# A change to a kernel

A Trainium2 kernel in raw Bass. Each change is traced through the code before it is run; then its result is given, and at the end why.

## The inputs

From the reference program:

~~~python
D_MODEL = 1024
BATCH = 1
SEQ = 512
DEPTH = 2
DEC_BATCH = 8
DEC_SEQ = 4
PAST_LEN = 2048
PAGE_SIZE = 128
N_A_LAYERS = DEPTH // 2
N_B_LAYERS = DEPTH - N_A_LAYERS
DN_HEADS = 6
DN_DK = 128
DN_DV = 128
DN_QK_W = DN_HEADS * DN_DK
DN_V_W = DN_HEADS * DN_DV
CONV_W = 4
CONV_CH = 2 * DN_QK_W + DN_V_W
DELTA_CHUNK = 64
MLA_HEADS = 6
Q_LORA = 384
KV_LORA = 256
QK_NOPE = 128
QK_ROPE = 64
V_HEAD = 128
MLA_SCALE = (QK_NOPE + QK_ROPE) ** -0.5
ROPE_THETA = 10000.0
Q_BLOCK = 128
MEM_TOKENS = 256
MEM_HEADS = 4
MEM_HD = 64
MEM_W = MEM_HEADS * MEM_HD
N_GROUPS = 4
EXP_PER_GROUP = 8
N_EXPERTS = N_GROUPS * EXP_PER_GROUP
TOP_K = 2
EXPERT_FF = 256
EPS = 1e-6
IN_A = CONV_CH + DN_V_W + 2 * DN_HEADS + MEM_W
OUT_A = DN_V_W + MEM_W
IN_B = Q_LORA + MEM_W
OUT_B = MLA_HEADS * V_HEAD + MEM_W
kernel_name = "yoco_gdn_mla_hmoe_decode_step"
F32 = jnp.float32
~~~

The reference program's inputs, by name, type and shape:

~~~text
x_prompt: float32 [1, 512, 1024]
x_sample: float32 [8, 4, 1024]
mem_prompt: float32 [1, 256, 1024]
state_delta: float32 [1, 8, 6, 128, 128]
cache_conv: float32 [1, 8, 3, 2304]
cache_kv_latent: float32 [160, 128, 256]
cache_k_rope: float32 [160, 128, 64]
cache_mem_k: float32 [2, 8, 256, 4, 64]
cache_mem_v: float32 [2, 8, 256, 4, 64]
page_table: int32 [8, 16]
g_mix: float32 [2, 1024]
g_ffn: float32 [2, 1024]
g_final: float32 [1024]
w_in_a: float32 [1, 1024, 3340]
conv_w: float32 [1, 4, 2304]
a_log: float32 [1, 6]
dt_bias: float32 [1, 6]
g_onorm: float32 [1, 128]
w_out_a: float32 [1, 1024, 1024]
g_kv_in: float32 [1024]
w_dkv: float32 [1024, 320]
g_kv_latent: float32 [256]
w_uk: float32 [256, 6, 128]
w_uv: float32 [256, 6, 128]
w_in_b: float32 [1, 1024, 640]
g_q: float32 [1, 384]
w_uq: float32 [1, 384, 1152]
w_out_b: float32 [1, 1024, 1024]
g_mem: float32 [2, 1024]
w_mem_k: float32 [2, 1024, 256]
w_mem_v: float32 [2, 1024, 256]
w_router_group: float32 [2, 1024, 4]
b_router_group: float32 [2, 4]
w_router_expert: float32 [2, 1024, 32]
b_router_expert: float32 [2, 32]
w_exp_gate: float32 [2, 32, 1024, 256]
w_exp_up: float32 [2, 32, 1024, 256]
w_exp_down: float32 [2, 32, 256, 1024]
~~~

## The kernel

This version passes the check below. Parts that the changes do not touch are left out, as marked.

~~~python
import itertools
from contextlib import ExitStack
import numpy as np
import concourse.bass as bass
from concourse import mybir
P = 128
F32 = mybir.dt.float32
I32 = mybir.dt.int32
U32 = mybir.dt.uint32
ALU = mybir.AluOpType
ACT = mybir.ActivationFunctionType
AX = mybir.AxisListType.X
D = 1024
DJ = D // P
SEQ, DB, DS = 512, 8, 4
NS = DB * DS
T = SEQ + NS
NC_P = SEQ // P
# ... lines 19 to 23 left out
QL, KL, RP = 384, 256, 64
NE, NG, EPG, FF = 32, 4, 8, 256
SLOTS = 64
EPS = 1e-6
BIG = 1e30
PAST = 2048
PAGE = 128
# ... lines 31 to 36 stand in the diff
    i, j = np.arange(P)[:, None], np.arange(P)[None, :]
    parts = {}
    parts["ident"] = (i == j)
    parts["upper"] = (i <= j)
    parts["lower_big"] = np.where(i > j, 0.0, BIG)
    parts["upper_neg"] = np.where(i <= j, 0.0, -BIG)
# ... lines 43 to 56 left out
    for name, f in (("cos", np.cos), ("sin", np.sin)):
        a = np.zeros((NCH * P, RP // 2), np.float32)
        a[:T] = f(ang)
        parts[name] = a.reshape(NCH, P, RP // 2).transpose(1, 0, 2).reshape(P, -1)
    parts["experts"] = np.broadcast_to(np.arange(NE)[None, :], (P, NE))
# ... lines 62 to 68 stand in the diff
    hq = np.arange(P)[:, None, None] % DS
    bb, tt = np.arange(DB)[None, :, None], np.arange(NS)[None, None, :]
    parts["new_keys"] = np.where((tt // DS == bb) & (tt % DS <= hq), 0.0, -BIG).reshape(P, -1)
    parts["same_row"] = (i % 32 == j % 32)
    parts["eighth"] = np.arange(P)[:, None] % 8
# ... lines 74 to 78 left out
    return at, np.ascontiguousarray(np.concatenate([np.asarray(a, np.float32) for a in parts.values()], 1))
# ... lines 80 to 82 left out
        self.eng, self.sem, self.n = eng, sem, 0
# ... lines 84 to 87 left out
def wait_after(eng, sem, value):
    if value > 0:
        eng.wait_ge(sem, value)
def build(nc, I, O, debug=()):
    ctx = ExitStack()
    with ctx:
# ... lines 94 to 96 left out
        def sem(name):
            s = nc.alloc_semaphore(name=name)
            stage_sems.append(s)
            return s
# ... lines 101 to 104 left out
        pp = [ctx.enter_context(nc.psum_tensor(f"pp{i}", [P, 1024], F32)) for i in range(4)]
        V, S, TE, G = nc.vector, nc.scalar, nc.tensor, nc.gpsimd
        consts = sb("consts", [P, CONSTS.shape[1]])
        def const(name):
            at, n = CONST_AT[name]
            return consts[:, at:at + n]
        ident, ones = const("ident"), const("ones")
        def bc(ap, axis, n):
            a = ap.unsqueeze(axis)
            shape = list(a.shape)
            shape[axis] = n
            return a.to_broadcast(shape)
# ... lines 117 to 128 left out
        def load(eng, slot, name, *pairs):
            for dst, src in pairs:
                eng.dma_start(dst, src).then_inc(s_ring[slot], 16)
# ... lines 132 to 137 left out
        def slot3(slot, n, j=DJ):
# ... lines 139 to 163 left out
        class Norm:
            def __init__(self, tag, src, rows, gain_to, where, kept_rows=None, sums=None):
# ... lines 166 to 173 left out
                self.squares, self.dve, self.root, self.scaled, self.turned, self.kept = (
                    sem(f"{tag}_{m}") for m in ("squares", "dve", "root", "scaled", "turned", "kept"))
# ... lines 176 to 194 left out
            def scale(self, dve, c):
                r = self.rows[c]
                if c >= self.nb:
                    dve.wait_ge(self.turned, c - self.nb + 1)
                V.tensor_scalar(self.xn[:r, c % self.nb, :], self.src[:r, c, :], self.ss[:r, c:c + 1], None, ALU.mult).then_inc(self.scaled, 1)
            def keep(self, dve, c):
                r = self.rows[c]
                dve.wait_ge(self.turned, c + 1)
                for g, dst in self.gain_to:
                    V.tensor_tensor(dst[:, :, offset(c):offset(c) + r], pp[c % 2][:].rearrange("p (j t) -> p j t", j=DJ)[:, :, :r],
                                    bc(gains[:, g, :], 2, r), ALU.mult).then_inc(self.kept, 1)
# ... lines 206 to 247 left out
        xs = nc.dram_tensor("normed_rows", (T, D), F32, kind="Internal").ap()
        ys = nc.dram_tensor("expert_rows", ((NE + OVER) * SLOTS, D), F32, kind="Internal").ap()
        over_rows = nc.dram_tensor("over_table", (P, 1), I32, kind="Internal").ap()
        over_tok = nc.dram_tensor("over_tokens", (OVER, SLOTS), I32, kind="Internal").ap()
# ... lines 252 to 270 left out
        s_mm, s_ev, s_tr, s_k, s_st, s_k0 = (sem(f"memkv_{m}") for m in ("product", "kept", "turned", "keys", "stored", "router_zeros"))
        with nc.Block() as block:
            @block.sync
            def _(sp):
# ... lines 275 to 299 left out
                for n in range(4):
                    l, m = divmod(n, 2)
                    sp.wait_ge(s_ev, n + 1)
                    for k, o in ((0, "mem_k_prompt"), (1, "mem_v_prompt")):
                        sp.dma_start(O[o][l, 0].rearrange("m h d -> m (h d)")[m * P:(m + 1) * P, :],
                                     kv[:, n, k * MEM:(k + 1) * MEM]).then_inc(s_st, 16)
                sp.wait_ge(s_st, 16 * 8)
# ... lines 307 to 398 left out
        IN = ctx.enter_context(ExitStack())
# ... lines 400 to 407 left out
        zero = sb("zero_rows", [SLOTS, D // 4], where=IN)
# ... lines 409 to 411 left out
        with nc.Block() as block:
            s_c, s_mm, s_raw, s_ch, s_sum, s_silu, s_tail, s_tr, s_tok, s_free, s_z, s_zk, s_st, s_zero, s_zrow, s_sq = (
                sem(f"in_{m}") for m in ("cache", "product", "raw", "chain", "summed", "silu", "tail", "turned", "rows", "slot_free", "z", "z_kept", "stored", "zeroed", "zero_row", "squares"))
            @block.sync
            def _(sp):
                sp.dma_start(cache_in[:], I["cache_conv"][0].rearrange("b r c -> (b r) c")).then_inc(s_c, 16)
                sp.wait_ge(s_zrow, 1)
                for q in range(4):
                    sp.dma_start(ys[NE * SLOTS:, q * 256:(q + 1) * 256].rearrange("(j s) d -> s j d", s=SLOTS), bc(zero[:], 1, OVER)).then_inc(s_st, 16)
# ... lines 421 to 430 stand in the diff
            @block.tensor
            def _(pe):
                def turn(n):
                    pe.wait_ge(s_silu, 2 * (n + 1))
# ... lines 435 to 441 left out
                for n in range(NT):
# ... lines 443 to 456 left out
                    if ct == 5:
                        pe.wait_ge(s_mm, n + 1)
                        pe.sem_inc(s_free, 1)
# ... lines 460 to 463 left out
                for c, r in enumerate(ROWS):
# ... lines 465 to 472 left out
                    ins.then_inc(s_z, 1)
# ... lines 474 to 479 left out
                ins.then_inc(s_z, 1)
                for pr in range(2):
# ... lines 482 to 485 left out
                    ins.then_inc(s_z, 1)
            @block.vector
            def _(dve):
# ... lines 489 to 492 left out
                for n in range(NT):
# ... lines 494 to 504 left out
                    dve.sem_inc(s_raw, 1)
# ... lines 506 to 517 left out
                dve.wait_ge(s_z, NCH + 1)
# ... lines 519 to 521 left out
                for pr in range(2):
                    dve.wait_ge(s_z, NCH + 2 + pr)
                    chain(V.tensor_copy(all_tokens(qmT[:, pr, :]), halves(pp[1 - pr])))
            @block.scalar
            def _(act):
# ... lines 527 to 552 left out
                for c, r in enumerate(ROWS):
                    act.wait_ge(s_z, c + 1)
# ... lines 555 to 580 left out
        with ExitStack() as cx:
# ... lines 582 to 584 left out
            s_a, s_d, s_t, s_k, s_g, s_n = (sem(f"prep_{m}") for m in ("act", "dve", "turned", "kept", "sums", "scaled"))
# ... lines 586 to 666 left out
        def delta_chunk(tag, c, r):
# ... lines 668 to 670 left out
            W = DN_H * r
# ... lines 672 to 675 left out
            s_pe, s_d, s_a, s_g = (sem(f"{tag}_{m}") for m in ("pe", "dve", "act", "pool"))
            return levels, upper, lower, tk, W, heads, ph, s_pe, s_d, s_a, s_g
        def delta_solve(tag, c, r, pe_tail, dve_tail, act_tail, sync_tail, pool_tail):
            levels, upper, lower, tk, W, heads, ph, s_pe, s_d, s_a, s_g = delta_chunk(tag, c, r)
# ... lines 680 to 790 left out
        with nc.Block() as block:
            @block.tensor
            def _(pe):
                def step(g, kind, c, lv=0):
# ... lines 795 to 876 left out
            def _(act):
                act.wait_ge(s_gs, 1)
                squares_at = itertools.count()
                def step(g, kind, c, lv=0):
                    at, xt, gt = (group(t[c % 2], g) for t in (AT2, XT2, GT2))
                    if kind == "ga":
                        act.wait_ge(d_G[g], c + 1)
                        act.activation(group(A, g), group(A, g), ACT.Exp, scale=-1.0).then_inc(d_exp[g], 1)
                        act.activation(gt, gt, ACT.Exp).then_inc(d_exp[g], 1)
                    elif kind == "at":
                        act.wait_ge(d_fill[g], NTH[kind, c])
                        act.activation(at, bank(0, g), ACT.Copy).then_inc(d_free[g], 1)
                    elif kind == "inv":
                        act.wait_ge(d_inv[g], NL * c + lv + 1)
                        if lv < NL - 1:
                            act.activation(group(X, g), bank(2, g), ACT.Copy).then_inc(d_X[g], 1)
                        act.activation(xt, bank(3, g), ACT.Copy).then_inc(d_XT[g], 1)
                    elif kind == "w":
                        act.wait_ge(d_fill[g], NTH[kind, c])
                        act.activation(group(w_rows, g), bank(0, g), ACT.Copy, scale=-1.0).then_inc(d_free[g], 1)
                    elif kind == "err":
                        act.wait_ge(d_fill[g], NTH[kind, c])
                        act.activation(group(e_rows, g), bank(0, g), ACT.Copy).then_inc(d_free[g], 1)
                    elif kind == "upd":
                        act.wait_ge(d_free[g], NTH["out", c])
                        for i in range(GH):
                            h = GH * g + i
                            wait_after(act, s_sq, next(squares_at))
                            act.activation(o_junk[:], rows_o[:, c, h * P:(h + 1) * P], ACT.Square, accum_out=gs[:, c, h:h + 1]).then_inc(s_sq, 1)
                both_lanes(step)
            @block.vector
            def _(dve):
# ... lines 909 to 911 left out
                def step(g, kind, c, lv=0):
                    d = chain[g]
                    hg = slice(GH * g, GH * (g + 1))
                    gt, xt, at = (group(t[c % 2], g) for t in (GT2, XT2, AT2))
                    A_, X_, Y_ = (group(t, g) for t in (A, X, Y))
                    b0 = bank(0, g)
                    orow = rows_o[:, c, GH * g * P:GH * (g + 1) * P].rearrange("p (h d) -> p h d", h=GH)
                    if kind == "off":
                        dve.wait_ge(d_off[g], NL * c + lv + 1)
                        V.copy_predicated(group(step_of[lv], g), level[lv], bank(1, g)).then_inc(d_Z[g], 1)
                        return
                    if kind == "init":
                        dve.wait_ge(d_A[g], c + 1)
                        wait_after(dve, d_off[g], NL * c)
                        d(V.tensor_tensor(X_, A_, masks["level1"], ALU.mult))
                        V.tensor_tensor(X_, X_, masks["ident"], ALU.add).then_inc(d_X0[g], 1)
                        dve.wait_ge(d_free[g], NTH["at", c])
                        d(V.tensor_tensor(xt, at, masks["level1T"], ALU.mult))
                        V.tensor_tensor(xt, xt, masks["ident"], ALU.add).then_inc(d_XT0[g], 1)
                        return
                    if kind in ("ga", "gb", "gc", "read", "out", "upd"):
                        dve.wait_ge(d_fill[g], NTH[kind, c])
                    if kind == "ga":
                        V.tensor_tensor(Y_, b0, bc(G_[:, c, hg], 2, P), ALU.subtract).then_inc(d_free[g], 1)
                        dve.wait_ge(d_free[g], NTH[kind, c])
                        d(V.scalar_tensor_tensor(A_, Y_, 0.0, masks["lower_big"], ALU.max, ALU.add))
                        V.scalar_tensor_tensor(gt, Y_, 0.0, masks["upper_neg"], ALU.min, ALU.add).then_inc(d_G[g], 1)
                    elif kind == "gb":
                        dve.wait_ge(d_exp[g], 2 * c + 1)
                        V.tensor_tensor(A_, A_, b0, ALU.mult).then_inc(d_free[g], 1)
                        dve.wait_ge(d_free[g], NTH[kind, c])
                        V.scalar_tensor_tensor(A_, A_, -1.0, bc(beta[:, c, hg], 2, P), ALU.mult, ALU.mult).then_inc(d_A[g], 1)
                    elif kind == "gc":
                        dve.wait_ge(d_exp[g], 2 * c + 2)
                        V.tensor_tensor(gt, gt, b0, ALU.mult).then_inc(d_free[g], 1)
                    elif kind == "read":
                        V.tensor_tensor(orow, b0, bc(eG[:, c, hg], 2, P), ALU.mult).then_inc(d_free[g], 1)
                    elif kind == "out":
                        V.tensor_tensor(orow, orow, b0, ALU.add).then_inc(d_free[g], 1)
                    elif kind == "upd":
                        for i in range(GH):
                            h = GH * g + i
                            ins = V.scalar_tensor_tensor(state[:, h, :], state[:, h, :], dec[:, c, h:h + 1], b0[:, i, :], ALU.mult, ALU.add)
                        ins.then_inc(d_free[g], 1)
# ... lines 956 to 968 left out
        def s_sync(sp, s_pe, s_d, s_a, s_g, n_lv):
            sp.dma_start(O["state_delta_prompt"][0, 0].rearrange("h k v -> k h v"), state[:]).then_inc(s_state, 16)
            B = 12 + 3 * n_lv
# ... lines 972 to 984 left out
        def store_s(sp, h, s_d, B):
            sp.wait_ge(s_d, B + 4 * (h + 1))
            sp.dma_start(O["state_delta_sample"][0, :, h].rearrange("b k v -> k b v"), sS[h % SB]).then_inc(s_sout[h % SB], 16)
        def s_pe_tail(pe, s_pe, s_d, s_a, s_g, n_lv):
            B = 12 + 3 * n_lv
            def first(h):
                k, o = h % 2, (h % 2) * 512
# ... lines 992 to 998 stand in the diff
                        TE.matmul(pp[2][NS:2 * NS, o:o + P], XT[0:NS, h, 0:NS], Vb[0:NS, h, :], start=False, stop=False)
                ins.then_inc(s_first, 1)
# ... lines 1001 to 1006 stand in the diff
                ins.then_inc(s_second, 1)
            pe.wait_ge(s_g, 3)
            first(0)
            for h in range(DN_H):
# ... lines 1011 to 1027 left out
        def s_pool_tail(pool, s_g):
# ... lines 1029 to 1031 left out
            for h in range(DN_H):
# ... lines 1033 to 1035 left out
                G.tensor_tensor(qwm[:, k, :, 0:NS], bc(qkT[:, h, SEQ:T], 1, DB), rowm, ALU.mult).then_inc(s_qw, 1)
                G.tensor_tensor(qwm[:, k, :, NS:2 * NS], bc(wts[:, h, :], 1, DB), rowm, ALU.mult).then_inc(s_qw, 1)
                if h >= 2:
                    pool.wait_ge(s_second, h - 1)
                G.tensor_tensor(km[k], bc(Kd[0:NS, h, :], 1, DB), bc(const("col_of")[0:NS, :], 2, P), ALU.mult).then_inc(s_km, 1)
# ... lines 1041 to 1057 left out
        with nc.Block() as block:
            s_a, s_d, s_g, s_t, s_k = (sem(f"gate_{m}") for m in ("act", "dve", "gated", "turned", "kept"))
            @block.scalar
            def _(act):
                act.wait_ge(s_d, 1)
                act.activation(gs[:], gs[:], ACT.Sqrt).then_inc(s_a, 1)
                for n in range(DN_H):
                    act.wait_ge(s_t, n + 1)
                    act.activation(mergedT[:, n, 0:SEQ], pp[n % 2][:, 0:SEQ], ACT.Copy)
                    act.activation(mergedT[:, n, SEQ:T], pp[n % 2][:, 512:512 + NS], ACT.Copy).then_inc(s_k, 1)
            @block.vector
            def _(dve):
                d = Chain(dve, s_d)
                d(V.tensor_scalar(gs[:], gs[:], 1.0 / P, EPS, ALU.mult, ALU.add))
                dve.wait_ge(s_a, 1)
# ... lines 1073 to 1079 left out
            def _(pe):
                for n in range(DN_H):
# ... lines 1082 to 1086 left out
                    TE.transpose(pp[n % 2][:, 512:512 + NS], rows_o[0:NS, NC_P, n * P:(n + 1) * P], ident[0:NS, 0:NS]).then_inc(s_t, 1)
        def memory_attention(l, qmT, mkc, mvc, KT, pr, prT, Zq, stat):
            s_in, s_s, s_m, s_x, s_p, s_t, s_e, s_o, s_k, s_kt, s_kk, s_z, s_d = (
                sem(f"mem{l}_{m}") for m in ("cache_in", "scores", "max", "exp", "probs", "turned", "turned_kept", "out", "merged",
                                             "keys_turned", "keys_kept", "queries", "dve"))
            scale = MHD ** -0.5
            with nc.Block() as block:
                @block.sync
                def _(sp):
                    for dst, src in ((mkc, I["cache_mem_k"]), (mvc, I["cache_mem_v"])):
                        for m in range(2):
                            sp.dma_start(dst[:, :, m, :], src[l].rearrange("b m h d -> m b (h d)")[m * P:(m + 1) * P]).then_inc(s_in, 16)
                @block.tensor
                def _(pe):
                    def scores(c):
                        if c == NC_P:
                            pe.wait_ge(s_kk, 4)
                            pe.wait_ge(s_z, 1)
# ... lines 1105 to 1117 left out
                    def turn(c):
# ... lines 1119 to 1126 left out
                        ins.then_inc(s_t, 1)
# ... lines 1128 to 1168 left out
                def _(act):
                    def exp(c):
                        act.wait_ge(s_m, c + 1)
                        act.wait_ge(s_s, c + 1)
                        if c >= 2:
                            act.wait_ge(s_t, c - 1)
# ... lines 1175 to 1180 left out
                    for c in range(NCH):
# ... lines 1182 to 1184 left out
                        act.wait_ge(s_t, c + 1)
# ... lines 1186 to 1195 left out
                def _(dve):
                    d = Chain(dve, s_d)
                    def maxima(c):
# ... lines 1199 to 1202 left out
                        dve.sem_inc(s_m, 1)
# ... lines 1204 to 1222 left out
                    ins.then_inc(s_z, 1)
# ... lines 1224 to 1290 left out
        DEEP = 5
        STEP = 2 * DEEP
        def experts(l, halves, prefetch=None):
            ME = ExitStack()
            with ME:
                def mb(name, shape, dt=F32):
                    return sb(f"{name}{l}", shape, dt, where=ME)
# ... lines 1298 to 1303 left out
                        got.append(v if len(shape) == 2 else v.rearrange("p (a b) -> p a b", a=shape[1]))
                        at += n
                    return got
                xn = mb("scaled_rows", [P, NCH, D])
                lg = mb("logits", [P, NCH, NG + NE])
# ... lines 1309 to 1314 stand in the diff
                n_i = mb("n_over_int", [P, 1], I32)
                gw = I["w_exp_gate"][l].rearrange("e (p j) n -> e p (j n)", p=P)
                uw = I["w_exp_up"][l].rearrange("e (p j) n -> e p (j n)", p=P)
                dw = I["w_exp_down"][l].rearrange("e (p j) n -> e p (j n)", p=P)
                class Lane:
                    def __init__(self, tag, deep, two, outs, row_step):
# ... lines 1321 to 1324 left out
                        self.st = [sem(f"{tag}_stored{k}") for k in range(outs)]
                        self.turned, self.gu, self.sg, self.h, self.ht, self.hT, self.xT, self.dn, self.y, self.order = (
                            sem(f"{tag}_{m}") for m in ("turned", "gate_up", "silu", "hidden", "hidden_turned", "hidden_T", "tile_T", "down", "out", "order"))
                main = Lane(f"moe{l}", DEEP, 2, DEEP, 16)
                over = Lane(f"over{l}", 1, 1, 1, 16 * SLOTS)
# ... lines 1330 to 1350 left out
                s_lg, s_xs = sem(f"route{l}_logits"), sem(f"route{l}_rows_stored")
                norm_transposed(f"normf{l}", x, ROWS, [(G_FFN + l, uT)], kept_rows=xn, sync_extra=weights_in_ring, on_chunk=chunk_logits, sums=x_sums,
                                rows_out=xs, rows_stored=s_xs)
                route_at = itertools.accumulate([0, 160, 160, 160, 160, 288, 60])
                oh1, oh2, rank, w2, tb, sc = (kept[:, o:o + n * k].rearrange("p (a b) -> p a b", a=n) for o, n, k in zip(
# ... lines 1356 to 1362 stand in the diff
                steps = {}
                def choose(dve, d):
                    gb4 = small[:, 12 + 36 * l:48 + 36 * l]
                    d(V.tensor_scalar(real, const("rows"), float(NS), None, ALU.is_lt))
# ... lines 1367 to 1392 left out
                        d(V.tensor_tensor(on, oh, bc(const("token"), 2, NE), ALU.mult))
# ... lines 1394 to 1396 left out
                    dve.wait_ge(s_r, 1)
                    for k, (oh, r, hot) in enumerate(((oh1, r1, hot1), (oh2, r2, hot2))):
                        d(V.tensor_tensor(w2, oh, pp[0][:, 0:NE * NCH].rearrange("p (c n) -> p c n", n=NE), ALU.mult))
                        d(V.tensor_reduce(r, w2, AX, ALU.add))
                        d(V.tensor_tensor(hot, bc(const("slots"), 1, NCH), bc(r, 2, SLOTS), ALU.is_equal))
                        steps[f"slots{k}"] = d.n
# ... lines 1403 to 1409 stand in the diff
                    for c in range(NC_P):
                        ins = TE.matmul(pp[0][:, NE * (c + 1):NE * NCH].rearrange("p (c n) -> p c n", n=NE), ones, bc(w1[:, c, :], 1, NC_P - c),
                                        start=False, stop=(c == NC_P - 1))
                    for c in range(NCH):
                        ins = TE.matmul(pp[1][:, 0:NE], ones, w1[:, c, :], start=(c == 0), stop=(c == NCH - 1))
                    ins.then_inc(s_r, 1)
# ... lines 1416 to 1419 left out
                    ins.then_inc(s_r, 1)
                def gate_exps(act):
                    act.wait_ge(s_d, steps["gates"])
                    act.activation(ge2, ge2, ACT.Exp).then_inc(s_a, 1)
                    act.activation(t, t, ACT.Exp).then_inc(s_a, 1)
                def make_gates(dve, d):
                    dve.wait_ge(s_a, 2)
# ... lines 1427 to 1446 left out
                    d(V.tensor_tensor(tmp, sel, const("experts"), ALU.mult))
# ... lines 1448 to 1451 left out
                    d(V.tensor_scalar(A, const("experts"), float(SLOTS), None, ALU.mult))
# ... lines 1453 to 1464 left out
                xg = xn[0:SLOTS, 0:DEEP, :]
                bufs = in_uT(*[[P, DJ, SLOTS]] * 2, *[[P, P]] * 4, *[[P, 2, SLOTS]] * 2, *[[P, D // 2]] * DEEP)
                xT, sg, hh, hT = (bufs[2 * n:2 * n + 2] for n in range(4))
                yr = bufs[8:]
                def credits(pe, dve, act, s):
                    if pe is not None:
                        pe.sem_inc(s.turned, s.deep)
                        pe.sem_inc(s.dn, s.deep)
                        pe.sem_inc(s.gu, s.deep)
                    if dve is not None:
                        dve.sem_inc(s.h, s.two)
                        dve.sem_inc(s.xT, 1)
# ... lines 1477 to 1484 stand in the diff
                    sp.wait_ge(s.dn, e + 1)
                    fetch_down(sp, s, k % s.deep, expert)
                def turn(pe, s, e, k, n):
                    pe.wait_ge(s.x[k % s.deep], s.row_step * (n + 1))
                    pe.wait_ge(s.xT, e + 1)
                    xv = xg[:, k % s.deep, :].rearrange("t (p j) -> t j p", j=DJ)
                    pe.sem_inc(s.order, 1)
                    for j in range(DJ):
                        ins = TE.transpose(pp[3][:, j * SLOTS:(j + 1) * SLOTS], xv[:, j, :], ident[:SLOTS, :SLOTS])
                    ins.then_inc(s.turned, 1)
# ... lines 1495 to 1507 left out
                def turn_hidden(pe, s, e, k):
# ... lines 1509 to 1511 left out
                    pe.sem_inc(s.order, 1)
# ... lines 1513 to 1523 left out
                def keep_tile(dve, s, e, k):
                    b = k % s.two
                    dve.wait_ge(s.turned, e + 1 + s.deep)
# ... lines 1527 to 1533 left out
                def keep_hidden(dve, s, e, k):
                    b = k % s.two
                    dve.wait_ge(s.ht, e + 1)
                    V.tensor_copy(hT[b][:], pp[1][:, 0:2 * SLOTS].rearrange("p (j t) -> p j t", j=2)).then_inc(s.hT, 1)
                def silu(act, s, e, k):
                    b = k % s.two
# ... lines 1540 to 1550 stand in the diff
                with nc.Block() as block:
                    @block.vector
                    def _(dve):
                        def step(e, k, last=False):
                            keep_hidden(dve, main, e - 1, (k - 1) % STEP)
                            if not last:
                                keep_tile(dve, main, e + 1, (k + 1) % STEP)
                            hidden(dve, main, e, k)
# ... lines 1559 to 1578 left out
                    def _(sp):
                        loops = (NE - DEEP) // STEP
                        with sp.Fori(0, loops) as i:
                            for k in range(DEEP, DEEP + STEP):
                                e = i * STEP + k
                                fetch(sp, main, e, k % STEP, bass.ds(e, 1))
                        for e in range(DEEP + loops * STEP, NE):
                            fetch(sp, main, e, e % STEP, slice(e, e + 1))
                        sp.wait_ge(s_d, steps["over"])
                        sp.dma_start(over_rows, over_i[:]).then_inc(s_z, 16)
# ... lines 1589 to 1599 stand in the diff
                    def _(pe):
                        def step(e, k, n, n_last, n_next):
                            gate_up(pe, main, e, k, n, 0)
                            turn_hidden(pe, main, e - 1, (k - 1) % STEP)
                            if n_next is not None:
                                turn(pe, main, e + 1, (k + 1) % STEP, n_next)
                            gate_up(pe, main, e, k, n, 1)
                            down(pe, main, e - 1, (k - 1) % STEP, n_last)
# ... lines 1608 to 1613 left out
                        with pe.Fori(0, loops) as i:
                            for k in range(1, 1 + STEP):
                                step(i * STEP + k, k % STEP, i * 2 + k // DEEP, i * 2 + (k - 1) // DEEP, i * 2 + (k + 1) // DEEP)
                        for e in rest:
                            step(e, e % STEP, e // DEEP, (e - 1) // DEEP, (e + 1) // DEEP if e + 1 < NE else None)
                        turn_hidden(pe, main, NE - 1, (NE - 1) % STEP)
# ... lines 1620 to 1639 stand in the diff
                        return (yr[1 + 2 * k][:, 0:NCH * SLOTS].rearrange("p (c n) -> p c n", c=NCH),
                                yr[2 + 2 * k][:, 0:NCH * (OVER + 1)].rearrange("p (c n) -> p c n", c=NCH))
                    def count(eng):
                        return eng.value_load(n_i[0:1, 0:1], min_val=0, max_val=OVER)
                    @block.sync
                    def _(sp):
                        n = count(sp)
                        with sp.If(n > 0):
                            sp.wait_ge(s_ot, 3)
                            sp.dma_start(over_tok, over_tok_i[:]).then_inc(s_z, 16)
                            sp.wait_ge(s_z, 32)
                            with sp.Fori(0, n) as j:
                                expert = sp.value_load(over_rows[bass.ds(j, 1), 0:1], min_val=0, max_val=NE - 1)
                                sp.wait_ge(over.turned, j + 1)
                                fetch(sp, over, j, 0, bass.ds(expert, 1))
                                for r in range(SLOTS):
                                    token = sp.value_load(over_tok[bass.ds(j, 1), r:r + 1], min_val=0, max_val=T - 1)
                                    sp.dma_start(xg[r:r + 1, 0, :], xs[bass.ds(token, 1), :]).then_inc(over.x[0], 16)
                    @block.tensor
                    def _(pe):
                        n = count(pe)
                        credits(pe, None, None, over)
                        with pe.If(n > 0):
                            pe.wait_ge(s_ot, 1)
# ... lines 1664 to 1667 left out
                            ins.then_inc(s_ot, 1)
# ... lines 1669 to 1675 left out
                    def _(dve):
                        n = count(dve)
                        credits(None, dve, None, over)
                        with dve.If(n > 0):
                            d = Chain(dve, s_od)
                            for k, p in enumerate((p1, p2)):
# ... lines 1682 to 1684 left out
                                d(V.scalar_tensor_tensor(lt, t, -float(SLOTS), p, ALU.mult, ALU.add))
                                d(V.tensor_scalar(lt, lt, float(1 - SLOTS * (NE - 1)), None, ALU.add))
                                d(V.tensor_tensor(hot, bc(const("slots"), 1, NCH), bc(lt, 2, SLOTS), ALU.is_equal))
                                d(V.tensor_tensor(tile[:, :, 0:OVER], tile[:, :, 0:OVER], tile[:, :, 1:OVER + 1], ALU.subtract))
# ... lines 1689 to 1695 stand in the diff
                                keep_hidden(dve, over, j, 0)
                    @block.scalar
# ... lines 1698 to 1707 stand in the diff
                s_y, s_c = [sem(f"gather{l}_{n}") for n in range(2 * NCH)], sem(f"combine{l}")
                s_sq = sem(f"x_squares{l}")
                combined.append(s_c)
                with nc.Block() as block:
# ... lines 1712 to 1721 left out
                    def _(pool):
                        for n in range(2 * NCH):
                            c, k = divmod(n, 2)
                            r = ROWS[c]
                            pool.indirect_dma_start(parts[n][:r, :], None, ys, bass.IndirectOffsetOnAxis(idx[:r, c, 2 + k:3 + k], 0)).then_inc(s_y[n], 16)
# ... lines 1727 to 1736 left out
        W_KV = KL + RP
# ... lines 1738 to 1775 left out
        with ExitStack() as cx:
# ... lines 1777 to 1780 left out
            tmp = sb("rope_tmp", [P, NCH, RP // 2], where=cx)
            st = sb("rms1", [P, 2, NCH], where=cx)
# ... lines 1783 to 1786 left out
            s_w, s_m, s_q, s_d, s_a, s_c, s_t, s_k, s_st, s_v, s_qm, s_i = (
                sem(f"kv_{m}") for m in ("weights", "product", "cq_product", "dve", "act", "copied", "turned", "kept", "stored", "uv", "queries", "small"))
            with nc.Block() as block:
                @block.sync
                def _(sp):
# ... lines 1792 to 1799 left out
                    sp.dma_start(O["kv_latent_prompt"][0].rearrange("(c p) n -> p c n", p=P), c_tok[:, 0:NC_P, :]).then_inc(s_st, 16)
                    sp.dma_start(O["kv_latent_sample"].rearrange("b t n -> (b t) n"), c_tok[0:NS, NC_P, :]).then_inc(s_st, 16)
                    sp.dma_start(O["k_rope_prompt"][0].rearrange("(c p) n -> p c n", p=P), kr_tok[:, 0:NC_P, :]).then_inc(s_st, 16)
                    sp.dma_start(O["k_rope_sample"].rearrange("b t n -> (b t) n"), kr_tok[0:NS, NC_P, :]).then_inc(s_st, 16)
                    sp.wait_ge(s_st, 64)
# ... lines 1805 to 1889 left out
        with ExitStack() as cx:
# ... lines 1891 to 1895 left out
            s_w, s_n, s_nk, s_r, s_rk, s_d, s_u, s_uk, s_l, s_lk, s_t, s_tk = (
# ... lines 1897 to 1995 left out
        with ExitStack() as cx:
            pr = [sb(f"pr{k}", [P, SEQ], where=cx) for k in range(2)]
            prT = [sb(f"prT{k}", [P, NC_P, P], where=cx) for k in range(2)]
            st = sb("attn_stat", [P, 4, DN_H * NC_P], where=cx)
            units = [(h, i) for h in range(DN_H) for i in range(NC_P)]
            s_s, s_m, s_x, s_p, s_t, s_e, s_o, s_k, s_d = (sem(f"attn_{m}") for m in ("scores", "max", "exp", "probs", "turned", "turned_kept", "out", "kept", "dve"))
            with nc.Block() as block:
# ... lines 2003 to 2063 left out
                def keep(dve, n):
                    h, i = units[n]
                    dve.wait_ge(s_o, n + 1)
                    o = (n % 2) * 512
                    V.tensor_copy(q_latT[:, h, :, i * P:(i + 1) * P], pp[2][:, o:o + 2 * P].rearrange("p (a t) -> p a t", a=2)).then_inc(s_k, 1)
# ... lines 2069 to 2097 left out
        with ExitStack() as cx:
# ... lines 2099 to 2102 left out
            st = sb("samples_stat", [P, 7, DB], where=cx)
# ... lines 2104 to 2108 left out
            outs = [ring[k][:, E8 * W_KV:E8 * W_KV + DB // 2 * KL].rearrange("p (i c) -> p i c", c=KL) for k in range(2)]
# ... lines 2110 to 2122 left out
            with nc.Block() as block:
# ... lines 2124 to 2209 left out
                def _(act):
                    def keep(b, groups):
                        for g in groups:
                            n = b * NGR + g
                            act.wait_ge(s_tr, n + 1)
                            if g == 0 and b >= 1:
                                act.wait_ge(s_s, b)
                            _, m, dst = group(b, g)
                            act.activation(dst, key_bank[n % NKB][0:m, :], ACT.Copy).then_inc(s_ea, 1)
# ... lines 2219 to 2235 left out
                def _(dve):
                    d = Chain(dve, s_d)
                    def keep(b, groups):
                        for g in groups:
                            n = b * NGR + g
                            dve.wait_ge(s_tr, n + 1)
                            if g == 1 and b >= 1:
                                dve.wait_ge(s_s, b)
                            _, m, dst = group(b, g)
                            V.tensor_copy(dst, key_bank[n % NKB][0:m, :]).then_inc(s_ed, 1)
# ... lines 2246 to 2328 left out
        with ExitStack() as cx:
# ... lines 2330 to 2332 left out
            s_g, s_r, s_d, s_y, s_o = (sem(f"final_{m}") for m in ("gain", "root", "dve", "rows", "stored"))
# ... lines 2334 to 2381 left out
~~~

## The check

Each version is built for the chip and then run in the instruction-level simulator with its race detector on. The run must end, and the outputs must be finite and agree with the reference within bounds. A version can fail by a data race, a semaphore race, a deadlock, NaN or inf, wrong values, a read of memory that it has not written, or a refusal by the build. The simulator fills memory that was never written with NaN and refuses most reads of bytes that still belong to an earlier tile. The race detector takes semaphore waits and drains, with what follows from them, as order. Queue order serves between TensorE's matmuls and transposes, except in the row-tile case below; on another engine it does not order a compute instruction's write after an earlier compute instruction's read, whatever the distance. It also counts as data races, when nothing orders them, two engines on one PSUM bank and 32-partition quadrant, reads included; two matmuls from different row tiles of one tiling mode into one bank and quadrant; and two Pool instructions in which different Q7 cores both read or both write the same 16 partitions, the cores being counted from each operand's start partition. A wait on an engine's compute instruction covers its earlier compute instructions. Most reads of SBUF or PSUM bytes last written under another tensor's name are refused, padding included.

## Change 1, to the kernel above

~~~diff
--- before.py
+++ after.py
@@ -31,6 +31,8 @@
 NPG = PAST // PAGE
 MLA_SCALE = (P + RP) ** -0.5
 OVER = 2 * T // SLOTS
+NO_ROW = 1024
+NO_OUT = 8192
 ROWS = [P] * NC_P + [NS]
 LEVELS = [1, 2, 4, 8, 16, 32, 64]
 def shape_constants():
@@ -62,7 +64,9 @@
     parts["rows"] = np.arange(P)[:, None]
     parts["slots"] = np.broadcast_to(np.arange(SLOTS)[None, :] + 1, (P, SLOTS))
     token = np.arange(P)[:, None] + P * np.arange(NCH)[None, :]
-    parts["token"] = np.where(token < T, token, 0)
+    parts["token"] = np.where(token < T, token - NO_ROW, 0)
+    parts["slot"] = np.arange(P)[:, None] % SLOTS
+    parts["half_row"] = 2 * (np.arange(P)[:, None] % SLOTS) + np.arange(P)[:, None] // SLOTS - NO_OUT
     parts["over_at"] = np.broadcast_to(SLOTS * (NE + np.arange(OVER + 1))[None, :], (P, OVER + 1))
     parts["first_of_4"] = np.broadcast_to(NG - np.arange(NG)[None, :], (P, NG))
     parts["first_of_32"] = np.broadcast_to(NE - np.arange(NE)[None, :], (P, NE))
@@ -421,10 +425,12 @@
                 for n, (slot, name, a, b) in enumerate((((0, "v", 1536, Z0)), (1, "z", Z0, R0), (0, "rest", R0, R0 + NR))):
                     sp.wait_ge(s_free, n + 1)
                     load(sp, slot, name, (slot3(slot, b - a), w_in[:, :, a:b]))
+                for q in range(4):
+                    sp.dma_start(ys[0:NE * SLOTS, q * 256:(q + 1) * 256].rearrange("(j s) d -> s j d", s=SLOTS), bc(zero[:], 1, NE)).then_inc(s_st, 16)
                 sp.wait_ge(s_tok, NT)
                 sp.dma_start(O["cache_conv_prompt"][0, 0], cache_out[0:3, :]).then_inc(s_st, 16)
                 sp.dma_start(O["cache_conv_sample"][0].rearrange("b r c -> (b r) c"), cache_out[3:27, :]).then_inc(s_st, 16)
-                sp.wait_ge(s_st, 96)
+                sp.wait_ge(s_st, 160)
             @block.gpsimd
             def _(pool):
                 G.memset(zero[:], 0.0).then_inc(s_zrow, 1)
@@ -992,7 +998,8 @@
                 pe.wait_ge(s_sin[h % SB], 16 * (h // SB + 1))
                 pe.wait_ge(s_qw, 2 * (h + 1))
                 if h >= 2:
-                    pe.wait_ge(s_d, B + 4 * (h - 1))
+                    pe.wait_ge(s_d, B + 4 * (h - 2) + 2)
+                    pe.wait_ge(s_a, 4 + h - 2)
                 for b in range(DB):
                     ins = TE.matmul(pp[2][0:2 * NS, o:o + P], qwm[:, k, b, :], sS[h % SB][:, b, :], start=(b == 0), stop=(b == DB - 1))
                     if b == 0:
@@ -1001,6 +1008,8 @@
             def second(h):
                 pe.wait_ge(s_a, 4 + h)
                 pe.wait_ge(s_km, h + 1)
+                if h >= 2:
+                    pe.wait_ge(s_d, B + 4 * (h - 1))
                 TE.matmul(pp[3][0:NS, (h % 2) * 512:(h % 2) * 512 + P], GT[0:NS, h, 0:NS], e[0:NS, h, :], start=True, stop=True)
                 for b in range(DB):
                     ins = TE.matmul(pp[h % 2][:, b * P:(b + 1) * P], km[h % 2][:, b, :], e[0:NS, h, :], start=True, stop=True)
@@ -1309,6 +1318,7 @@
                 gate = mb("gates", [P, 2, NCH])
                 idx = mb("row_index", [P, NCH, 4], I32)
                 tok_i = mb("token_of_slot", [SLOTS, NE], I32)
+                out_i = mb("row_of_slot", [P, NE], I32)
                 over_i = mb("over_int", [P, 1], I32)
                 over_tok_i = mb("token_of_over_slot", [OVER, SLOTS], I32)
                 kept = mb("route_kept", [P, 1008])
@@ -1356,7 +1366,7 @@
                     route_at, (NCH, NCH, NCH, NCH, 9, 12), (NE, NE, NE, NE, NE, NCH)))
                 ge2 = kept[:, 988:1008].rearrange("p (a b) -> p a b", a=NCH)
                 w1, em, on1, on2, hot1, hot2, ge, real = in_uT(*[[P, NCH, NE]] * 4, *[[P, NCH, SLOTS]] * 2, [P, NCH, NG], [P, 1])
-                s_d, s_a, s_r, s_t, s_z, s_ot = (sem(f"route{l}_{m}") for m in ("dve", "act", "ranks", "tokens", "table", "over_tokens"))
+                s_d, s_a, s_r, s_t, s_z, s_ot, s_pad = (sem(f"route{l}_{m}") for m in ("dve", "act", "ranks", "tokens", "table", "over_tokens", "pads_zeroed"))
                 gl, el = lg[:, :, 0:NG], lg[:, :, NG:]
                 gmax, gval, v1, v2, m1, t, r1, r2, a1, lt, p1, p2 = (sc[:, k, :] for k in range(12))
                 cnt, no, oin, ob, A, Bt, sel, tmp, ov = (tb[:, k, :] for k in range(9))
@@ -1403,7 +1413,11 @@
                     d(V.tensor_copy(rank, pp[0][:, 0:NE * NCH].rearrange("p (c n) -> p c n", n=NE)))
                     d(V.tensor_copy(cnt, pp[1][:, 0:NE]))
                     dve.wait_ge(s_r, 2)
-                    V.tensor_copy(tok_i[:], pp[3][0:SLOTS, 0:NE]).then_inc(s_t, 1)
+                    V.tensor_scalar(tok_i[:], pp[3][0:SLOTS, 0:NE], float(NO_ROW), None, ALU.add).then_inc(s_t, 1)
+                    d(V.tensor_scalar(sel, const("experts"), float(2 * SLOTS), const("half_row"), ALU.mult, ALU.add))
+                    d(V.tensor_scalar(tmp, cnt, const("slot"), None, ALU.is_gt))
+                    d(V.tensor_tensor(sel, sel, tmp, ALU.mult))
+                    V.tensor_scalar(out_i[:], sel, float(NO_OUT), None, ALU.add).then_inc(s_t, 1)
                 def rank_tokens(pe):
                     pe.wait_ge(s_d, steps["chosen"])
                     TE.matmul(pp[0][:, 0:NE * NCH], const("upper"), w1.rearrange("p c n -> p (c n)"), start=True, stop=False)
@@ -1477,8 +1491,6 @@
                         dve.sem_inc(s.hT, 1)
                     if act is not None:
                         act.sem_inc(s.y, 1)
-                        for st in s.st:
-                            act.sem_inc(st, 32)
                 def fetch(sp, s, e, k, expert):
                     sp.wait_ge(s.gu, e + 1)
                     fetch_gate_up(sp, s, k % s.deep, expert)
@@ -1540,11 +1552,12 @@
                     act.wait_ge(s.gu, e + 1 + s.deep)
                     act.wait_ge(s.h, e + 1)
                     act.activation(sg[b][:], pp[0][:, b * 512:b * 512 + P], ACT.Silu).then_inc(s.sg, 1)
-                def store(act, s, e, k, n, dst):
+                def keep_out(act, s, e, k):
                     b = k % s.outs
                     act.wait_ge(s.dn, e + 1 + s.deep)
-                    act.wait_ge(s.st[b], 32 * n + 32)
                     act.activation(yr[b][:], pp[2][:, 0:512], ACT.Copy).then_inc(s.y, 1)
+                def store(act, s, e, k, dst):
+                    b = k % s.outs
                     act.wait_ge(s.y, e + 2)
                     for q in range(2):
                         act.dma_start(dst[:, q * 512:(q + 1) * 512], yr[b][q * SLOTS:(q + 1) * SLOTS, :]).then_inc(s.st[b], 16)
@@ -1589,11 +1602,29 @@
                         sp.wait_ge(s_z, 16)
                     @block.gpsimd
                     def _(pool):
+                        def gather(e):
+                            pool.wait_ge(main.turned, e + 1)
+                            pool.indirect_dma_start(xg[:, e % DEEP, :], None, xs, bass.IndirectOffsetOnAxis(tok_i[:, e:e + 1], 0),
+                                                    bounds_check=T - 1, oob_is_err=False).then_inc(main.x[e % DEEP], 16)
+                        def scatter(e):
+                            pool.wait_ge(main.y, e + 2)
+                            pool.indirect_dma_start(ys.rearrange("r (q d) -> (r q) d", q=2), bass.IndirectOffsetOnAxis(out_i[:, e:e + 1], 0), yr[e % DEEP][:], None,
+                                                    bounds_check=2 * (NE + OVER) * SLOTS - 1, oob_is_err=False).then_inc(main.st[e % DEEP], 16)
+                        G.memset(xn[NS:SLOTS, NC_P, :], 0.0).then_inc(s_pad, 1)
+                        pool.wait_ge(s_pad, 1)
                         pool.wait_ge(s_xs, 16 * NCH)
                         pool.wait_ge(s_t, 1)
-                        for e in range(NE):
-                            pool.wait_ge(main.turned, e + 1)
-                            pool.indirect_dma_start(xg[:, e % DEEP, :], None, xs, bass.IndirectOffsetOnAxis(tok_i[:, e:e + 1], 0)).then_inc(main.x[e % DEEP], 16)
+                        for e in range(DEEP):
+                            gather(e)
+                        pool.wait_ge(s_t, 2)
+                        for e in range(DEEP, NE):
+                            gather(e)
+                            if e >= DEEP + 2:
+                                scatter(e - DEEP - 2)
+                        for e in range(NE - DEEP - 2, NE):
+                            scatter(e)
+                        for b in range(DEEP):
+                            pool.wait_ge(main.st[b], 16 * (-(-(NE - b) // DEEP)))
                     loops = (NE - 2) // STEP
                     rest = range(1 + loops * STEP, NE)
                     @block.tensor
@@ -1620,20 +1651,16 @@
                         down(pe, main, NE - 1, (NE - 1) % STEP, (NE - 1) // DEEP)
                     @block.scalar
                     def _(act):
-                        def step(e, k, n):
-                            silu(act, main, e, k)
-                            store(act, main, e - 1, (k - 1) % STEP, n, ys[bass.ds((e - 1) * SLOTS, SLOTS), :])
+                        def keep(e):
+                            wait_after(act, main.st[e % DEEP], 16 * (e // DEEP))
+                            keep_out(act, main, e, e)
                         credits(None, None, act, main)
                         gate_exps(act)
                         silu(act, main, 0, 0)
-                        with act.Fori(0, loops) as i:
-                            for k in range(1, 1 + STEP):
-                                step(i * STEP + k, k % STEP, i * 2 + (k - 1) // DEEP)
-                        for e in rest:
-                            step(e, e % STEP, (e - 1) // DEEP)
-                        store(act, main, NE - 1, (NE - 1) % STEP, (NE - 1) // DEEP, ys[bass.ds((NE - 1) * SLOTS, SLOTS), :])
-                        for b in range(DEEP):
-                            act.wait_ge(main.st[b], 32 + 32 * (-(-(NE - b) // DEEP)))
+                        for e in range(1, NE):
+                            silu(act, main, e, e)
+                            keep(e - 1)
+                        keep(NE - 1)
                 with nc.Block() as block:
                     s_od = sem(f"over{l}_dve")
                     def over_hot(k):
@@ -1689,7 +1716,7 @@
                                 d(V.tensor_tensor(tile[:, :, 0:OVER], tile[:, :, 0:OVER], bc(const("token"), 2, OVER), ALU.mult))
                             dve.sem_inc(s_ot, 1)
                             dve.wait_ge(s_ot, 2)
-                            V.tensor_copy(over_tok_i[:], pp[1][0:OVER, 0:SLOTS]).then_inc(s_ot, 1)
+                            V.tensor_scalar(over_tok_i[:], pp[1][0:OVER, 0:SLOTS], float(NO_ROW), float(T - 1), ALU.add, ALU.min).then_inc(s_ot, 1)
                             with dve.Fori(0, n) as j:
                                 keep_tile(dve, over, j, 0)
                                 hidden(dve, over, j, 0)
@@ -1698,10 +1725,13 @@
                     def _(act):
                         n = count(act)
                         credits(None, None, act, over)
+                        act.sem_inc(over.st[0], 32)
                         with act.If(n > 0):
                             with act.Fori(0, n) as j:
                                 silu(act, over, j, 0)
-                                store(act, over, j, 0, j, ys[bass.ds(j * SLOTS + NE * SLOTS, SLOTS), :])
+                                act.wait_ge(over.st[0], j * 32 + 32)
+                                keep_out(act, over, j, 0)
+                                store(act, over, j, 0, ys[bass.ds(j * SLOTS + NE * SLOTS, SLOTS), :])
                                 act.wait_ge(over.st[0], j * 32 + 64)
                 parts = [slots[2 + n // 6][:, (n % 6) * D:(n % 6 + 1) * D] for n in range(2 * NCH)]
                 junk = slots[3][:, 4 * D:6 * D].rearrange("p (k d) -> p k d", k=2)
~~~

### Trace

1. The hunks in order:
- Constants NO_ROW=1024 and NO_OUT=8192.
- `token` shifted by -1024; new columns `slot` and `half_row`.
- Four more zeroing DMAs into `ys`; `s_st` target 96 to 160.
- Delta sample tail: `first` waits less on `s_d` and adds `s_a`; `second` gains an `s_d` wait.
- New `out_i`; new `s_pad`.
- `tok_i` through an add, then `out_i` from `sel` and `tmp`; `s_t` reaches 2.
- The +32 credits on `st` leave `credits`.
- `store` splits into `keep_out` and `store`.
- Pool: memset of `xn`, bounded gathers, scatters, final waits.
- ScalarE: unrolled loop with `keep`.
- Overflow lane: token add and min, own 32 credit, split store.

2. Constants. `const(name)` returns `consts[:, at:at + n]`. Both new parts are (128, 1), so each is a legal pointer scalar. `CONSTS.shape[1]` sizes the tensor, and all parts are concatenated and cast together. The consts tensor grows 8 bytes per partition and `out_i` takes 128. The whole sum cannot be formed, and this growth is small.

3. Zero fill. The source is `zero` [64, 256] broadcast to [64, 32, 256]. The destination is 2048 rows viewed as s=64, j=32, d=256, so the shapes agree. The queue already waits `s_zrow` >= 1. Completions are 4 + 4 + 2 = 10 DMAs, or 160, equal to the new wait. The DMAs therefore land before the block ends and before layer 0's scatters.

4. Delta tail. Can `first(2)` overwrite bank 0 of `pp[2]` while head 0 is still read? It waits `s_d` >= B+2 and `s_a` >= 4. `second(0)` waits `s_a` >= 4 for `e[0:NS, 0, :]`, so 4 marks head 0's ScalarE step. `store_s` shows four `s_d` steps per head. The VectorE lines of a head are left out, so whether its steps 3 and 4 read `pp[2]` is not visible. `second` writes `pp[3]` and `pp[h % 2]`, with `s_d` >= B+4(h-1), which is all four steps of head h-2. For h=5 that is B+16, heads 0 to 3. The banks head 5 reuses belong to head 3, so `second` is closed. The split fits a layout where `pp[2]` serves the first two steps; nothing printed contradicts it.

5. Token indices. A filled slot sums exactly one term, token-1024, and the add gives the token. An empty slot sums 0 and gives 1024, above T-1 = 543, so its row is skipped. Token 0 gives -1024 and comes back as 0. All integers are exact in fp32. VectorE may read `pp[3]`, and `s_r` >= 2 precedes.

6. Output indices. For expert e and partition p, `sel` = 128e + 2(p%64) + p//64 - 8192, times (cnt > slot), plus 8192. For e=3, p=70, slot 6 filled: 384+12+1 = 397. Row 3·64+6 = 198, half 1, is 2·198+1 = 397. `store` put partition q*64+s into half q of row s, the same mapping. OVER = 1088//64 = 17, so the bound is 2·49·64-1 = 6271. An empty slot gives 8192 and is skipped; the largest filled index is 4095. `cnt` comes from a ones product and is present on all 128 partitions. Counts over 64 enable all slots.

7. Does reuse of `sel` and `tmp` harm anything? They are slices of `tb` in `kept`. The printed later use writes `tmp` from a `sel` in the overflow planning. Three new operations go through the chain before `out_i` reads. `out_i` increments `s_t` rather than `s_d`, but the next chained instruction's wait covers earlier VectorE instructions. The printed `tmp` and `A` steps lie well after. The lines that next write `sel` are left out; several chained operations, gates included, precede the planning.

8. Skipped gather rows. `xg` is `xn[0:64, 0:5, :]`. Chunks 0 to 3 have rows 0 to 63 written by the norm, and chunk 4 has rows 0 to 31. `G.memset(xn[NS:SLOTS, NC_P, :])` fills rows 32 to 63 under the same name. `s_pad` >= 1 precedes the gathers, and the transposes wait on `main.x`, so the memset is ordered before them. An empty slot then holds finite stale data. Its output row is independent, since tokens only mix through identity transposes, and it is skipped by the scatter. `s_xs` >= 16·5 orders the row stores before any overwrite.

9. Scatter ordering. `main.y` starts at 1; `keep_out` of e makes it e+2, and `scatter(e)` waits e+2. `keep(e)` waits `st[e%5]` >= 16·(e//5). For e=0 there is no wait; for e=5 it is 16, scatter 0; for e=31 it is 96, scatters 1, 6, 11, 16, 21 and 26. One scatter is in flight per slot semaphore, so the count is unambiguous. The removed 32 credits match these zero-based waits. Final waits: b=0 and b=1 want 112 (seven each), b=2 to 4 want 96 (six each). Total 32.

10. Can the queues deadlock? Pool issues gathers 0 to 6, then gather 7 and scatter 0, up to gather 31 and scatter 24, then 25 to 31. Gather 7 needs `turned` >= 8, which with 5 credits is tile 2 turned; that happens in PE step 1. Scatter 0 needs `keep(0)`, which needs down 0 in the same step. `keep(5)` needs scatter 0. Middle: `keep(15)` needs scatter 10, behind gather 17, which needs tile 12 turned in step 11, before down 15. Tail: `keep(31)` needs scatter 26, behind only `keep(26)`. `s_t` >= 2 comes from VectorE work that needs nothing of Pool's. No cycle.

11. ScalarE indices. `silu` with k=e uses e%2, the same as (e%10)%2. `keep_out` uses e%5. The first writes to `yr` still follow down 0.

12. Concurrent scatters. Scatters e and e+1 can be in flight together into `ys`. Their real rows, 128e to 128e+127, are disjoint. Would a detector take the whole of `ys` as each footprint? The Trainium skill demands unique indices within one DMA: valid ones are unique, and repeats of 8192 are out of bounds and skipped. The skill does not say how a footprint is reckoned. This stays a possible risk. The combine gathers begin in a later block, after the final waits.

13. Overflow lane. Empty gives min(1024, 543) = 543, legal for `value_load`. The 32 credit plus wait j·32+32, and then j·32+64 after two stores, equal the old counts. `over.y` waits are unchanged.

14. Forecast. No certain fault was found. The riskiest new access is the indirect scatter from `yr`, closed by `main.y` >= e+2 before it and `wait_after(act, main.st[e % DEEP], 16 * (e // DEEP))` for reuse. What remains is the hidden VectorE readers of `pp[2]` and the reckoning of overlapping scatters, both of which would surface as a data race. A pass is the likelier result.

Verdict before the run: it passes the check (chance of passing: 76 in 100).

### Result

The version passed the check. It also gave the right result on a Trainium2 chip.

## Why change 1 passed

A near version deadlocked:

~~~text
DeadlockException: Deadlock detected!
simulate(): machine quiescent with 5 timeline(s) still parked — deadlock:
  The program has branches, so an instruction said to be still to come may never run.
  Core 0: PL is stuck at I-5664 (EventSemaphore, just after kernel.py:1609): moe0_stored0 (Sem117) is 112 and must be >= 128. Everything found on this core that adds to it has run; PL I-5656 (DMACopy, kernel.py:1609) is the last in program order.
[cut]
~~~

From that version to this one:

~~~diff
--- before.py
+++ after.py
@@ -426,8 +426,10 @@
                     sp.wait_ge(s_free, n + 1)
                     load(sp, slot, name, (slot3(slot, b - a), w_in[:, :, a:b]))
+                for q in range(4):
+                    sp.dma_start(ys[0:NE * SLOTS, q * 256:(q + 1) * 256].rearrange("(j s) d -> s j d", s=SLOTS), bc(zero[:], 1, NE)).then_inc(s_st, 16)
                 sp.wait_ge(s_tok, NT)
                 sp.dma_start(O["cache_conv_prompt"][0, 0], cache_out[0:3, :]).then_inc(s_st, 16)
                 sp.dma_start(O["cache_conv_sample"][0].rearrange("b r c -> (b r) c"), cache_out[3:27, :]).then_inc(s_st, 16)
-                sp.wait_ge(s_st, 96)
+                sp.wait_ge(s_st, 160)
             @block.gpsimd
             def _(pool):
@@ -1623,5 +1625,5 @@
                             scatter(e)
                         for b in range(DEEP):
-                            pool.wait_ge(main.st[b], 16 + 16 * (-(-(NE - b) // DEEP)))
+                            pool.wait_ge(main.st[b], 16 * (-(-(NE - b) // DEEP)))
                     loops = (NE - 2) // STEP
                     rest = range(1 + loops * STEP, NE)
~~~

The easiest place to break was the count on `main.st`. The old `credits` added 32 to each of these semaphores, and the old waits carried that offset. The change removes the credit from `main`, so every wait on these semaphores must count from zero.

Slot 0 gets scatters 0, 5, 10, 15, 20, 25 and 30: seven increments of 16, or 112. The final wait `16 * (-(-(NE - b) // DEEP))` asks for 16·7 = 112. Slot 1 also reaches 112, and slots 2 to 4 reach 96, for 32 scatters in all.

The near version asked for `16 + 16 * (...)`, which is 128 for slot 0. Its message says `moe0_stored0` is 112 and must be >= 128, with everything that adds to it already run. Pool waited for ever.

Reuse inside the loop is zero-based too: `wait_after(act, main.st[e % DEEP], 16 * (e // DEEP))` asks nothing for e=0 and 16 for e=5, which scatter 0 supplies. The rule, that a wait must not exceed the sum of its increments, comes from the code and the message.

The near version also lacked the zero fill of `ys`. It stopped on the semaphore, so what the missing fill alone would do is not run.

The trace in hindsight. The forecast was right. Step 9 decided it: it listed the final waits as 112 for slots 0 and 1 and 96 for the rest, and 112 is exactly the value at which the near version's semaphore stood. Step 10 showed that gathers and scatters on Pool form no cycle.

Steps 4 and 7 rested on left-out lines: the VectorE readers of `pp[2]`, and the next writer of `sel`. Step 12 left open how overlapping scatters into `ys` are reckoned. The pass settles all three for the checker. The right result on the chip agrees, but does not by itself prove the ordering.

To carry over. When a change removes initial credits from a semaphore and gives it a new producer, recount every wait on it from zero, including the closing waits, against the number of increments each slot really receives.
